# A change to a kernel

A Trainium2 kernel in Tile. Each change is traced through the code before it is run; then its result is given, and at the end why.

## The inputs

From the reference program:

~~~python
D_MODEL = 1024
BATCH = 1
SEQ = 1024
DEPTH = 2
GRID_W = 64
CTX_LEN = 256
N_MIXERS = 2
N_A = (DEPTH + N_MIXERS - 1) // N_MIXERS
N_B = DEPTH // N_MIXERS
LAST_CTX_READER = (DEPTH - 1) - ((DEPTH - 1) % N_MIXERS)
ALPHA = (2 * DEPTH) ** 0.25
BETA = (8 * DEPTH) ** -0.25
GLA_HEADS = 4
GLA_DK = D_MODEL // 2
GLA_DV = D_MODEL
GLA_DK_HEAD = GLA_DK // GLA_HEADS
GLA_DV_HEAD = GLA_DV // GLA_HEADS
GLA_RANK = 16
GLA_GATE_NORM = 16.0
GLA_CHUNK = GRID_W
GLA_Q_SCALE = GLA_DK_HEAD ** -0.5
GLA_CTX_COLS = GLA_DK + GLA_DV + 2 * GLA_RANK
GLA_IN = GLA_CTX_COLS + GLA_DK + GLA_DV
GM_WIDTH = 3 * D_MODEL
GM_GROUPS = 4
GM_CHUNK = 128
GM_ROWS_PER_CHUNK = GM_CHUNK // GRID_W
FFN_HIDDEN = -(-8 * D_MODEL // (3 * 256)) * 256
kernel_name = 'hybrid_gla_gmlp_prefix_dit'
_drawn_inputs = setup_inputs
def setup_inputs(seed: int = 0) -> dict:
    key = jax.random.key(seed)
    ks = jax.random.split(key, 24)
    D = D_MODEL
    def nrm(k, shape, s):
        return jax.random.normal(k, shape, jnp.float32) * s
    return {
        'x': nrm(ks[0], (BATCH, SEQ, D), 1.0),
        'c': nrm(ks[1], (BATCH, D), 1.0),
        'ctx': nrm(ks[2], (BATCH, CTX_LEN, D), 1.0),
        'c_ctx': nrm(ks[3], (D,), 1.0),
        'mod_w': nrm(ks[4], (DEPTH, D, 6 * D), 0.5 * D ** -0.5),
        'mod_b': nrm(ks[5], (DEPTH, 6 * D), 0.02),
        'ln_g': 1.0 + nrm(ks[6], (DEPTH, 2, D), 0.02),
        'ln_b': nrm(ks[7], (DEPTH, 2, D), 0.02),
        'gla_w_in': nrm(ks[8], (N_A, D, GLA_IN), D ** -0.5),
        'gla_w_decay': nrm(ks[9], (N_A, 2, GLA_RANK, GLA_DK), GLA_RANK ** -0.5),
        'gla_b_decay': 1.0 + nrm(ks[10], (N_A, 2, GLA_DK), 0.1),
        'gla_norm_g': 1.0 + nrm(ks[11], (N_A, GLA_DV_HEAD), 0.02),
        'gla_w_out': nrm(ks[12], (N_A, GLA_DV, D), BETA * GLA_DV ** -0.5),
        'gm_w_in': nrm(ks[13], (N_B, D, 2 * GM_WIDTH), D ** -0.5),
        'gm_ln_g': 1.0 + nrm(ks[14], (N_B, GM_WIDTH), 0.02),
        'gm_ln_b': nrm(ks[15], (N_B, GM_WIDTH), 0.02),
        'gm_w_s': nrm(ks[16], (N_B, GM_GROUPS, GM_CHUNK, GM_CHUNK), GM_CHUNK ** -0.5),
        'gm_b_s': 1.0 + nrm(ks[17], (N_B, GM_CHUNK, GM_GROUPS), 0.02),
        'gm_w_out': nrm(ks[18], (N_B, GM_WIDTH, D), BETA * GM_WIDTH ** -0.5),
        'ffn_w_gate': nrm(ks[19], (DEPTH, D, FFN_HIDDEN), D ** -0.5),
        'ffn_w_up': nrm(ks[20], (DEPTH, D, FFN_HIDDEN), D ** -0.5),
        'ffn_w_down': nrm(ks[21], (DEPTH, FFN_HIDDEN, D), BETA * FFN_HIDDEN ** -0.5),
    }
def setup_inputs(seed=0):
    import zlib
    import numpy as np
    out = dict(_drawn_inputs(seed))
    spreads = {}
    factors = {'ctx': 6.738,
     'c_ctx': 8.0,
     'mod_b': 4.215,
     'gla_w_decay': 4.64,
     'gla_b_decay': 8.0,
     'gla_norm_g': 39.487,
     'gm_ln_g': 47.88,
     'gm_ln_b': 50.073,
     'gm_b_s': 51.106}
    for name, (base, spread) in spreads.items():
        noise = np.random.default_rng([zlib.crc32(name.encode()), seed]).standard_normal(out[name].shape)
        drawn = base * np.exp(spread * noise) if base else spread * noise
        out[name] = __import__('jax').numpy.asarray(drawn.astype(out[name].dtype))
    for name, factor in factors.items():
        out[name] = (out[name] * factor).astype(out[name].dtype)
    return out
~~~

## The kernel

This version passes the check below. Parts that the changes do not touch are left out, as marked.

~~~python
import math
from contextlib import ExitStack
import concourse.bass as bass
import concourse.tile as tile
from concourse import mybir
from concourse._compat import with_exitstack
F32 = mybir.dt.float32
F32R = mybir.dt.float32r
U32 = mybir.dt.uint32
NOSYNC = mybir.DependencyInfo(mybir.DependencyClass.NoSync, mybir.DependencyReason.DATA)
AF = mybir.ActivationFunctionType
ALU = mybir.AluOpType
P = 128
D = 1024
NF = D // P
T = 1024
NT = T // P
LC = 256
NH = 4
# ... lines 20 to 24 left out
HID = 2816
NHID = HID // P
GMW = 3072
NGM = GMW // P
# ... lines 29 to 37 left out
FR = 10
BG = 2
EARLY = 4
BGR = 2
FBG = 2
VDEL = 2
LATE = 2
LATES = (2, 0)
LEADF = 2
# ... lines 47 to 52 stand in the diff
TAIL = 3
AHD = 2
FETCH = 2
HEAD = 2
@with_exitstack
def backbone(
    ctx: ExitStack,
    tc: tile.TileContext,
    x, c, ctx_in, c_ctx, mod_w, mod_b, ln_g, ln_b,
    gla_w_in, gla_w_decay, gla_b_decay, gla_norm_g, gla_w_out,
    gm_w_in, gm_ln_g, gm_ln_b, gm_w_s, gm_b_s, gm_w_out,
    ffn_w_gate, ffn_w_up, ffn_w_down,
    cst, tri, msk,
    out,
):
    nc = tc.nc
    V = nc.vector
    S = nc.scalar
    G = nc.gpsimd
    PSUM = bass.MemoryType.PSUM
    DRAM = bass.MemoryType.DRAM
    cp = ctx.enter_context(tc.tile_pool(name="cp", bufs=1))
    rp = ctx.enter_context(tc.tile_pool(name="rp", bufs=6))
# ... lines 76 to 82 left out
    dr = ctx.enter_context(tc.tile_pool(name="dr", bufs=1, space=DRAM))
    cnt = [0]
    def nm(s):
        cnt[0] += 1
        return f"{s}_{cnt[0]}"
    def R(shape=(P, D), dt=F32):
        return rp.tile(list(shape), dt, tag="r", name=nm("raw"))
    def W(shape, dt=F32R):
        return wp.tile(list(shape), dt, tag="w", name=nm("w"))
    def Z(shape=(P, D), dt=F32, name="z"):
        return zp.tile(list(shape), dt, tag="z", name=nm(name))
    def SS(shape=(P, 512), dt=F32, name="s"):
        return sp.tile(list(shape), dt, tag="s", name=nm(name))
# ... lines 96 to 99 left out
    def PM(shape=(P, 512)):
        return pm.tile(list(shape), F32, tag="pm", name=nm("pm"))
    def PA(shape=(P, 512)):
        return pa.tile(list(shape), F32, tag="pa", name=nm("pa"))
    def f32(ap):
        return ap.bitcast(F32)
    def sub_lo(lo, src, hi):
        V.tensor_tensor(out=lo, in0=src, in1=f32(hi), op=ALU.subtract)
    def mm3(ps, lhs, rhs, first, last):
        nc.tensor.matmul(ps, lhsT=lhs[0], rhs=rhs[0], start=first, stop=False)
        nc.tensor.matmul(ps, lhsT=lhs[0], rhs=rhs[1], start=False, stop=False)
        nc.tensor.matmul(ps, lhsT=lhs[1], rhs=rhs[0], start=False, stop=last)
    def mmf(ps, lhsT, rhs, first=True, last=True):
        nc.tensor.matmul(ps, lhsT=lhsT, rhs=rhs, start=first, stop=last)
# ... lines 114 to 128 left out
    ps = PA()
# ... lines 130 to 135 left out
    def ada_acc(i, n):
        acc = Z(name="ada")
# ... lines 138 to 151 left out
    box = {}
    pending = []
    def background(steps):
        for _ in range(steps):
# ... lines 156 to 162 left out
        ps = PA()
# ... lines 164 to 166 left out
    def ada_row(key, i, n):
        acc = yield from ada_acc(i, n)
# ... lines 169 to 176 left out
        box[key] = d[0, :]
# ... lines 178 to 180 left out
    def next_cols(key, i, s, li, n_sh, n_sc):
        Sc, Bc = col_tile("S" + key), col_tile("B" + key)
# ... lines 183 to 185 left out
        V.tensor_scalar(Sc, Sc, 1.0, None, op0=ALU.add)
        t = TT(name="lb")
        o = 48 + (i * 2 + s) * 8
        V.tensor_tensor(out=t[:, 0:NF], in0=cols1[:, o:o + 8], in1=Sc, op=ALU.mult)
        V.tensor_tensor(out=Bc, in0=Bc, in1=t[:, 0:NF], op=ALU.add)
        V.scalar_tensor_tensor(Sc, Sc, -0.5, cols1[:, 32 + o:40 + o], op0=ALU.mult, op1=ALU.mult)
        box[key] = (Sc, Bc)
# ... lines 193 to 195 left out
    for n in range(2):
        rows, sums = PM(), Z((P, 2, 512), name="ada")
# ... lines 198 to 210 left out
        ps = PA((P, NF, 2))
# ... lines 212 to 225 left out
    ps = PA()
# ... lines 227 to 230 left out
    def make_a(src, Sc, Bc, dst, n):
        w = n * P
        for f in range(NF):
# ... lines 234 to 238 left out
            hi, lo = dst(f)
# ... lines 240 to 249 left out
    def a_dst2(tp):
        half, o = tp // 2, (tp % 2) * 256
        return lambda f: tuple(A[half][p][f // 2][:, f % 2, o:o + 256] for p in range(2))
    def load2(src, tp):
        ts = []
# ... lines 255 to 273 left out
    def w_col(w, c0):
        raw = R((P, NF, P))
        nc.sync.dma_start(raw, w[:, c0:c0 + P].rearrange("(k p) c -> p k c", p=P))
        hi, lo = W((P, NF, P)), W((P, NF, P))
# ... lines 278 to 280 left out
    def w_blk(w, c0):
        his, los = [], []
        for g in range(2):
# ... lines 284 to 286 left out
            hi, lo = W((P, 4, 256)), W((P, 4, 256))
# ... lines 288 to 292 left out
    def w_down(w, j, grow, after=None, early=False):
# ... lines 294 to 297 left out
        G.tensor_tensor(out=raw, in0=raw, in1=grow, op=ALU.mult)
        hi, lo = Z(dt=F32R, name="wd"), Z(dt=F32R, name="wd") if early else W((P, D))
# ... lines 300 to 335 left out
        tc.add_manual_dep(pre.ins, after.ins.name, NOSYNC, reason="table set")
# ... lines 337 to 351 left out
        V.tensor_tensor(out=dst[64:96, :], in0=ps[64:96, :], in1=f32(dst[64:96, :]), op=ALU.subtract)
# ... lines 353 to 356 left out
    for half in range(2):
        ps = PM()
# ... lines 359 to 384 left out
    KQ = {}
    def qk_proj(c0, scale, key, half, ctile=None):
        tiles = KQ.setdefault(key, [None] * 4)
        for q in range(2):
            tiles[half * 2 + q] = Z((P, NH, 256), name=key)
        for h in range(NH):
# ... lines 391 to 393 left out
            for q in range(2):
                dst = tiles[half * 2 + q][:, h, :]
                src = ps[:, q * 256:(q + 1) * 256]
# ... lines 397 to 405 left out
    def v_proj(half, with_ctx):
        for vb in range(NH):
            wb = w_blk(w_in, 512 + vb * 256)
            for tpair in range(half * 2, half * 2 + 2):
# ... lines 410 to 412 left out
                vt = SS((P, 2, 256), name="vt")
# ... lines 414 to 429 left out
    for _ in qk_proj(0, 1.0, "k", 1, kc):
        background(BG)
    ps = PM((P, LC))
    proj_col(ps, wa_v, ac_rhs)
    stack(ASC, ps, LC)
    for _ in v_proj(1, True):
        background(BG)
    def gates(d, stk, o):
        ps = PM()
# ... lines 439 to 441 left out
        after_set(S.activation(u, u, AF.Exp, scale=-1.0), expln)
        S.activation(u, u, AF.Ln, bias=1.0)
        V.scalar_tensor_tensor(u, ps, 0.0, u, op0=ALU.min, op1=ALU.subtract)
        g = Z((P, 2, 512), F32R, "g")
        S.copy(g[:, 0, :], u)
        G.tensor_tensor(out=g[:, 1, :], in0=u, in1=f32(g[:, 0, :]), op=ALU.subtract)
        return g
    def cums(ps, g, h, tmat):
        nc.tensor.matmul(ps, lhsT=g[:, 0, h * P:(h + 1) * P], rhs=tmat, start=True, stop=False)
        nc.tensor.matmul(ps, lhsT=g[:, 1, h * P:(h + 1) * P], rhs=tmat, start=False, stop=True)
# ... lines 452 to 462 left out
    def back_step(t):
        def put(new):
            Sb[t - 1] = new
        def load():
            vt = Z(name="vt")
# ... lines 468 to 471 left out
    def chain(steps):
        def decay(s):
            s["g"] = gates(s["d"], s["stk"], s["o"])
        def keys(s):
            tmat, s["e0"], s["dl"] = ((TFK, 2, 1), (TBK, 0, 128))[s["d"]]
            E = s["E"] = Z((P, 4, 256), name="E")
# ... lines 478 to 493 left out
        def state(s):
            old, new, E = s["old"](), Z((P, NH, 256), name="S"), s["E"]
# ... lines 496 to 515 left out
    def rstd(ss, n, scale, eps, sqrt=False):
        v = TT(name="var")[:, 0:n]
        V.tensor_scalar(v, ss, scale, eps, op0=ALU.mult, op1=ALU.add)
# ... lines 519 to 531 left out
        V.scalar_tensor_tensor(y, w, 3.0, y, op0=ALU.subtract, op1=ALU.mult)
# ... lines 533 to 543 left out
    def stage1(n):
# ... lines 545 to 550 left out
        E = W((P, 8, P), F32)
# ... lines 552 to 557 left out
        V.tensor_tensor(out=Q[:, 1:4:2, :], in0=E[:, 1:4:2, :], in1=kh.to_broadcast([P, 2, P]), op=ALU.mult)
        V.tensor_tensor(out=Q[:, 4:6, :], in0=E[:, 4:6, :], in1=qh.to_broadcast([P, 2, P]), op=ALU.mult)
        G.tensor_tensor(out=Q[:, 6:7, :], in0=E[:, 6:7, :], in1=kh, op=ALU.mult)
# ... lines 561 to 569 left out
        V.tensor_tensor(out=X, in0=px[:, 0, :], in1=diag2, op=ALU.mult)
# ... lines 571 to 573 left out
    def stage3(n):
# ... lines 575 to 583 left out
        vt, po = tk["v"], tk["po"]
# ... lines 585 to 595 left out
        S.activation(junk, oh, AF.Square, accum_out=tk["ssq"][:, h:h + 1])
# ... lines 597 to 602 left out
    def row_tile(src, scale, after=None):
# ... lines 604 to 609 left out
        queue_after(S.activation(row, raw, AF.Copy, scale=scale), after)
# ... lines 611 to 616 left out
        for half in range(2):
# ... lines 618 to 631 left out
    def forward():
        stage0(0)
        for n in range(NS + 2):
# ... lines 635 to 640 left out
                og["first"], og["steps"] = og_ops(OGB[0])
# ... lines 642 to 655 left out
            yield
    steps = ([ctx_step(1, 0), ctx_step(1, 1), ctx_step(0, 0), ctx_step(0, 1)]
             + [back_step(t) for t in range(NT - 1, 0, -1)])
    slots = chain(steps)
    fwd = forward()
    done, item = 0, 0
    for work in (qk_proj(CTX_COLS, Q_SCALE, "q", 1), qk_proj(0, 1.0, "k", 0), v_proj(0, False),
                 qk_proj(CTX_COLS, Q_SCALE, "q", 0)):
        for _ in work:
# ... lines 665 to 668 left out
            if item > 20 - LEADF:
                next(fwd)
            while done < (len(steps) + 3) * item // 20:
                next(slots, None)
                done += 1
            background(BG)
    background(99)
    for _ in fwd:
        pass
    DT0, DT1, MT = PM, PA, PA
    def down_tok(t, lhs, wds):
        res = []
        for ch in range(2):
# ... lines 682 to 685 left out
            res.append(ps)
        return res
    def add_acc(acc, pss):
        for ch in range(2):
            sl = slice(ch * 512, (ch + 1) * 512)
            V.tensor_tensor(out=acc[:, sl], in0=acc[:, sl], in1=pss[ch], op=ALU.add)
    def stats_tok(acc):
        st = kp.tile([P, 2, 6], F32, tag="st", name=nm("st"))
        for ch in range(2):
            V.bn_stats(out=st[:, ch, :], in_=acc[:, ch * 512:(ch + 1) * 512])
        mv = TT(name="mv")
        V.bn_aggr(out=mv[:, 0:2], in_=st)
        return mv[:, 0:1], rstd(mv[:, 1:2], 1, 1.0, LN_EPS, True)
    TB, KR = {}, {}
    def new_op(name):
        TB[name] = [[Z((P, 2, 512), F32R, "t" + name.lower()) for _ in range(2)] for _ in range(2)]
    def turned(src, f):
        ps = MT()
        for t in range(4):
            nc.tensor.transpose(ps[:, t * P:(t + 1) * P], src[t][:, f * P:(f + 1) * P], ident)
        return ps
    def make_first(src, Sc, Bc):
        for g, name in enumerate(("B11", "B21")):
            new_op(name)
            KR[g] = [Z((P, 2, 512), F32, "kr") for _ in range(2)]
            for f in range(4):
                ff = g * 4 + f
                S.activation(KR[g][f // 2][:, f % 2, :], turned(src, ff), AF.Identity,
                             scale=Sc[:, ff:ff + 1], bias=Bc[:, ff:ff + 1])
                if f % 2:
                    hi, lo = [TB[name][p][f // 2] for p in range(2)]
                    S.copy(hi, KR[g][f // 2])
# ... lines 718 to 757 stand in the diff
    P3, P4 = ("S4", "B22", 2), ("A22", "T4", 1)
    P5, P6, P7 = ("S1", "T1", 2), ("S2", "T2", 1), ("S3", "T3", 1)
    PROD = [P1, P5, P6, P2, P7, P3, P4]
    REST = [P5, P6, P7, P3, P4]
    def w_ops(first, second, split, lead):
        a11, a12 = first()
        add = ALU.add
        yield split(a11)
        if lead:
            yield split(a12)
        a21, a22 = second()
        G.tensor_tensor(out=a11, in0=a11, in1=a21, op=add)
        V.tensor_tensor(out=a21, in0=a21, in1=a22, op=add)
        yield split(a21)
        V.tensor_tensor(out=a21, in0=a11, in1=a22, op=add)
        yield split(a21)
        if not lead:
            yield split(a12)
        G.tensor_tensor(out=a12, in0=a12, in1=a21, op=add)
        yield split(a11)
        yield split(a12)
        yield split(a22)
    slow = []
    def hp():
        return tc.high_priority(30)
    def step():
        if slow:
            slow[0] -= 1
            if slow[0] < 0:
                slow[0] = slow[2] - 1
                if next(slow[1], 1) == 1:
                    slow.clear()
    def run_units(units, lead):
        gens = [u[0](True) for u in units[:lead]] or [units[0][0](False)]
        rs, xss = [{} for _ in units], [{} for _ in units]
        def preload(n, src):
            xss[n][1] = units[n][2](1)
            for d, q in zip(xss[n][1], src):
                if units[n][4]:
                    nc.tensor.matmul(d, lhsT=t_op("B11", 0, 0)[:, 0:P], rhs=t_op("B11", 0, 0), start=True, stop=True)
                box["p1"] = S.copy(d, q)
        def prod(n, p, op):
            _, product, acc_of, _, _ = units[n]
            xs, r = xss[n], rs[n]
            new = p[2] not in xs
            if new:
                xs[p[2]] = acc_of(p[2])
            product(xs[p[2]], op, p[1], new)
            step()
            def piece(k):
                r[k] = [SS(name=k) for _ in xs[p[2]]]
                for d, q in zip(r[k], xs[p[2]]):
                    S.copy(d, q)
            with hp():
                if p is P1:
                    if n < lead:
                        piece("p1")
                    else:
                        preload(n, xs[0])
                elif p is P5:
                    piece("e")
                elif p is P6:
                    piece("u2")
# ... lines 821 to 854 stand in the diff
            raws = []
            def load():
                for g in range(2):
                    raw = R((P, 4, 256))
                    nc.sync.dma_start(
                        raw, w[g * 512:(g + 1) * 512, c0:c0 + 256].rearrange("(k p) c -> p k c", p=P))
                    raws.append(raw)
                return [raw[:, :, 0:P] for raw in raws]
            return w_ops(load, lambda: [raw[:, :, P:256] for raw in raws], split, lead)
        def split(src):
            op = W((P, 2, 4, P))
            S.copy(op[:, 0], src)
            sub_lo(op[:, 1], src, op[:, 0])
            return op
        def product(ps, op, i, first):
            for kt in range(4):
                for n, (a, b) in enumerate(((0, 0), (0, 1), (1, 0))):
                    nc.tensor.matmul(ps[0], lhsT=op[:, a, kt, :], rhs=t_op(i, kt, b),
                                     start=first and kt == 0 and n == 0, stop=kt == 3 and n == 2,
                                     skip_group_check=True)
# ... lines 875 to 890 stand in the diff
        mul(V, half(ga, 1), t)
# ... lines 892 to 911 stand in the diff
            mean, y = stats_tok(a)
            if t in NV:
                V.tensor_scalar(a, a, mean, y, op0=ALU.subtract, op1=ALU.mult)
                return
            my = TT(name="my")[:, 0:1]
            V.scalar_tensor_tensor(my, mean, -1.0, y, op0=ALU.mult, op1=ALU.mult)
# ... lines 918 to 926 stand in the diff
        def norm(a, t):
            mean, y = stats_tok(a)
            cuts = 2 if t == NT - 1 else 1
            for n in range(cuts):
                w = D // cuts
                sl = slice(n * w, (n + 1) * w)
                V.scalar_tensor_tensor(a[:, sl], a[:, sl], mean, grow[:, sl], op0=ALU.subtract, op1=ALU.mult)
                V.scalar_tensor_tensor(a[:, sl], a[:, sl], y, brow[:, sl], op0=ALU.mult, op1=ALU.add)
                nc.sync.dma_start(out[0, t * P:(t + 1) * P, sl], a[:, sl])
        return norm, lambda half: iter(())
    def last_block(run, js, finish, units):
        run(js, range(4), True)
        first = finish(0)
        for n, t in enumerate(range(4, NT)):
            next(first, None)
            if n == 0:
                next(units, None)
            run(js, [t], True)
        for _ in first:
            pass
        second = finish(1)
        slow.extend([DELAY, second, GAP])
        next(units, None)
        slow.clear()
        for _ in second:
            pass
        for _ in units:
            pass
    def residual(i, s, xn_d):
        def start(after):
            grow = row_tile(ln_g[i, s], 1.0, after)
            brow = row_tile(ln_b[i, s], 1.0, after)
            yield
            for t in range(NT):
                acc[t] = Z(name="acc")
                queue_after(nc.sync.dma_start(acc[t], xn_d[t * P:(t + 1) * P, :]), after)
                V.scalar_tensor_tensor(acc[t], acc[t], -0.5 * ALPHA, grow, op0=ALU.mult, op1=ALU.mult)
                V.scalar_tensor_tensor(acc[t], brow, ALPHA, acc[t], op0=ALU.mult, op1=ALU.add)
                yield
        return start
    def out_product(n, h_d, w_out, gate, kind, fin, after, start, units):
        sub, add, mul = ALU.subtract, ALU.add, ALU.mult
# ... lines 969 to 972 left out
        def src(k, c, d):
            rows = w_out[d * 512:d * 512 + pairs(d) * 256, c * 512:(c + 1) * 512]
            return rows.rearrange("(s h p) c -> h p s c", h=2, p=P)[k]
        def more(t, k, c, d):
            G.dma_start(t[:, 0:pairs(d)], src(k, c, d), accum_op=add)
        def fetch(p, d):
            m = pairs(d)
            a = R((P, 2, 512), F32R)
            rows = h_d[d * 256:d * 256 + m * P, LEFT[p]].rearrange("(s p) c -> p s c", p=P)
            nc.sync.dma_start(f32(a[:, 0:m]), rows)
            if p in (1, 2, 3):
                head = p == 1 and d < HEAD
                b = R((P, 2, 512)) if head else Z((P, 2, 512), name="wq")
                load = nc.sync.dma_start(b[:, 0:m], src(*{1: (0, 0), 2: (1, 0), 3: (1, 1)}[p], d))
# ... lines 987 to 993 left out
        def prep(p, d, a, b):
            m = pairs(d)
            av, bv = a[:, 0:m], b[:, 0:m]
            head = p == 1 and d < HEAD
            hi_a, hi_b, lo_b = W((P, 2, 512), F32R), W((P, 2, 512), F32R), (W if head else Z)((P, 2, 512), F32R)
            if p in NEG[kind]:
                S.activation(hi_a[:, 0:m], f32(av), AF.Copy, scale=-1.0)
                V.scalar_tensor_tensor(av, f32(av), -1.0, f32(hi_a[:, 0:m]), op0=mul, op1=sub)
            else:
                S.copy(hi_a[:, 0:m], f32(av))
                V.tensor_tensor(out=av, in0=f32(av), in1=f32(hi_a[:, 0:m]), op=sub)
            S.copy(hi_b[:, 0:m], bv)
            sub_lo(lo_b[:, 0:m], bv, hi_b[:, 0:m])
            if p == 2:
                if d < HEAD:
                    raw[1, d] = Z((P, 2, 512), name="wq")
                    nc.sync.dma_start(raw[1, d][:, 0:m], src(0, 0, d))
                more(raw[1, d], 0, 1, d)
            elif p in (5, 6, 3):
# ... lines 1013 to 1015 left out
        loads, ops = [], []
        def operands(k):
            while len(ops) <= min(k + AHD, len(todo) - 1):
                while len(loads) <= min(len(ops) + FETCH, len(todo) - 1):
                    loads.append(fetch(*todo[len(loads)]))
                j = len(ops)
                ops.append(prep(*todo[j], *loads[j]))
            return ops[k]
        def tile_mm(ps, op, d, t, first):
            (ha, la), (hb, lb) = op
            m = pairs(d)
            for s in range(m):
                c = slice(t * P, (t + 1) * P)
                for i, (a, b) in enumerate(((ha, hb), (ha, lb), (la, hb))):
                    nc.tensor.matmul(ps, lhsT=a[:, s, c], rhs=b[:, s, :], start=first and s == 0 and i == 0,
                                     stop=s == m - 1 and i == 2, skip_group_check=True)
        banks = {}
        def product(p, x, among=None, done=None, tail=0):
            new = x not in banks
            if new:
                banks[x] = [(PM, PM, PA)[x]() for _ in range(4)]
            k0 = todo.index((p, 0))
            for d in range(nd - tail):
                op = operands(k0 + d)
                for t in range(4):
                    tile_mm(banks[x][t], op, d, t, new and d == 0)
                    if d == nd - 1:
                        done(t, banks[x][t])
                if among is not None:
                    next(among, None)
            if tail:
                last = [operands(k0 + d) for d in range(nd - tail, nd)]
                next(units, None)
                for t in range(4):
                    for d, op in zip(range(nd - tail, nd), last):
                        tile_mm(banks[x][t], op, d, t, False)
                    done(t, banks[x][t])
        grow = row_tile(box[gate], 1.0, after)
        g1, g2 = half(grow, 0), half(grow, 1)
        pz = [Z((P, 2, 512), name="p1") for _ in range(2)]
        p1 = [pz[t // 2][:, t % 2, :] for t in range(4)]
        e, u2 = {}, {}
        def to_acc(t, c, v, op):
            a = half(acc[t], c)
            V.tensor_tensor(out=a, in0=a, in1=v, op=op)
        def tt(o, a, b, op):
# ... lines 1062 to 1071 stand in the diff
        def done6(t, ps):
            if t % 2 == 0:
                u2[t] = Z((P, 2, 512), name="u2")
                u2[t + 1] = u2[t][:, 1, :]
                u2[t] = u2[t][:, 0, :]
            S.copy(u2[t], ps)
        def done3(t, ps):
            tt(u2[t], u2[t], ps, add)
        def done7(t, ps):
            tt(e[t], e[t], ps, add)
        def done4(t, ps):
            c = SS(name="c21")
            tt(c, ps, g1, mul)
            to_acc(4 + t, 0, c, add)
            norm(acc[4 + t], 4 + t)
        def first_half():
            for t in range(4):
                tt(u2[t], u2[t], g2, mul)
                to_acc(t, 1, u2[t], sub)
                norm(acc[t], t)
                yield
            yield from finish(0)
        def rest_half():
            for t in range(4):
                tt(e[t], e[t], g2, mul)
                to_acc(4 + t, 1, e[t], sub)
                yield
        def every(gen, k):
            n = 0
            while True:
                if n % k == 0:
                    next(gen, None)
                n += 1
                yield
        def both(*gens):
            while True:
                for g in gens:
# ... lines 1109 to 1122 stand in the diff
        product(3, 2, None, done3)
        first = first_half()
        product(7, 1, first, done7)
        rest = rest_half()
        next(rest)
        product(4, 1, both(first, rest), done4, TAIL)
        for _ in first:
            pass
        second = finish(1)
        slow.extend([DELAY, second, GAP])
        next(units, None)
        slow.clear()
        for _ in second:
            pass
        for _ in units:
            pass
    xn1 = dr.tile([T, D], F32, name="xn1")
    norm, finish = finish_next(0, 0, "SB1", xn1, box["F"])
    def og_run(ops, ts, last=False):
        lhs, wds, first = ops
        for t in ts:
            pss = down_tok(t, lhs, wds)
            if first:
                xt = R()
                nc.sync.dma_start(xt, x[0, t * P:(t + 1) * P, :])
                acc[t] = Z(name="acc")
                for ch in range(2):
                    sl = slice(ch * 512, (ch + 1) * 512)
                    V.scalar_tensor_tensor(acc[t][:, sl], xt[:, sl], ALPHA, pss[ch], op0=ALU.mult, op1=ALU.add)
            else:
                add_acc(acc[t], pss)
            if last:
                norm(acc[t], t)
# ... lines 1156 to 1171 stand in the diff
                    residual(*ln, xn_d), units)
    h0_d = dr.tile([HID // 2, 7, 512], F32, name="h0_d")
    h1_d = dr.tile([HID // 2, 7, 512], F32, name="h1_d")
    xn2 = dr.tile([T, D], F32, name="xn2")
    xn3 = dr.tile([T, D], F32, name="xn3")
    for _ in og["steps"]:
        pass
    op = og["first"]
    for fs in OGB[1:]:
        nxt, steps = og_ops(fs)
        for t in range(NT):
            og_run(op, [t])
            for _ in range(2 * (t + 1) * len(fs) // NT - 2 * t * len(fs) // NT):
                next(steps)
        op = nxt
# ... lines 1187 to 1189 left out
    gw_in = gm_w_in[0]
    gv_d = dr.tile([T, GMW], F32, name="gv_d")
    gu_d = dr.tile([GMW // 2, 7, 512], F32, name="gu_d")
    NVB = GMW // 512
    gst = cp.tile([P, NT, NVB, 6], F32, name="gst")
    def unit_tok(w, c0, vb):
        def load(g, o):
            raw = R((P, 4, 256))
            nc.sync.dma_start(raw, w[g * 512:(g + 1) * 512, c0 + o:c0 + o + 256].rearrange("(k p) c -> p k c", p=P))
            return raw
        def operands(lead):
            return w_ops(lambda: [load(0, 0), load(1, 0)], lambda: [load(0, 256), load(1, 256)], split, lead)
        def split(src):
            hi, lo = W((P, 4, 256)), W((P, 4, 256))
            S.copy(hi, src)
            sub_lo(lo, src, hi)
            return hi, lo
        def product(ps, op, i, first):
            for h in range(2):
                for q in range(2):
                    o, t = ps[h][:, q * 256:(q + 1) * 256], h * 2 + q
                    for kt in range(4):
                        for n, (a, b) in enumerate(((0, 0), (0, 1), (1, 0))):
# ... lines 1213 to 1241 stand in the diff
    nc.sync.dma_start(bs_col, gm_b_s[0])
    per_g = NGM // GMG
    gm, vhs = {}, {}
    def v_stats():
        for t in range(NT):
            V.bn_aggr(out=mv[:, t, :], in_=gst[:, t])
        V.tensor_scalar(gr[:, 0, :], rstd(mv[:, :, 1], NT, 1.0, LN_EPS, True), -0.5, None, op0=ALU.mult)
        V.scalar_tensor_tensor(gr[:, 1, :], mv[:, :, 0], -1.0, gr[:, 0, :], op0=ALU.mult, op1=ALU.mult)
    def spatial_load(g):
        raw = gm[g] = KK(name="gw")
        nc.sync.dma_start(raw, gm_w_s[0, g])
    def spatial_turn(g):
        ps = PA((P, P))
        nc.tensor.transpose(ps, gm[g], ident)
# ... lines 1256 to 1258 left out
        gm[g] = [wT, dg]
    def spatial_rows(g):
        wT, dg = gm[g]
        ps = PA((P, 2, P))
        mmf(ps[:, 0, :], ones, wT)
        mmf(ps[:, 1, :], ones, dg)
        rows = [KK(name="rows") for _ in range(2)]
        for q in range(2):
            V.tensor_copy(rows[q], ps[:, q, :])
        gm[g] = [wT] + rows
    def v_load(ct):
        vh = vhs[ct] = Z((P, NT, P))
        nc.sync.dma_start(vh, gv_d[:, ct * P:(ct + 1) * P].rearrange("(t p) c -> p t c", p=P))
    def v_norm(ct):
        vh = vhs[ct]
        for t in range(NT):
            S.activation(vh[:, t, :], vh[:, t, :], AF.Identity, scale=gr[:, 0, t:t + 1], bias=gr[:, 1, t:t + 1])
    def ready(u, g):
        if g is not None:
            spatial_turn(g)
        v_norm(2 * u)
        yield
        if g is not None:
            spatial_rows(g)
        v_norm(2 * u + 1)
        yield
    def v_mix(ct, gu):
        wT, rs, rb = gm[ct // per_g]
        vh = vhs.pop(ct)
        bias = KK(name="bias")
        V.scalar_tensor_tensor(bias, rs, cols1[:, 24 + ct:25 + ct], rb,
                               op0=ALU.mult, op1=ALU.add)
        for half in range(2):
            pv = PA((P, 4, P))
            for q in range(4):
                mmf(pv[:, q, :], vh[:, half * 4 + q, :], wT)
            s = SS((P, 4, P), name="sv")
            V.scalar_tensor_tensor(s, pv, cols1[:, ct:ct + 1],
                                   bias.unsqueeze(1).to_broadcast([P, 4, P]), op0=ALU.mult, op1=ALU.add)
            sl = slice(half * 512, (half + 1) * 512)
            G.tensor_tensor(out=gu[:, sl], in0=gu[:, sl], in1=s.rearrange("p a c -> p (a c)"), op=ALU.mult)
    def v_next(u):
        if u == GMW // 256:
            return
        g = 2 * u // per_g if u == 0 else (2 * u + 2) // per_g
        g = g if g not in gm and g < GMG else None
        v_load(2 * u)
        v_load(2 * u + 1)
        if g is not None:
# ... lines 1308 to 1321 stand in the diff
    ffn_down(0, h0_d, "g2", (0, 0), xn1, lambda after: finish_next(0, 1, "SB2", xn2, after), gm_units())
    out_product(NGM // 2, gu_d, gm_w_out[0], "g3", "gm", lambda after: finish_next(1, 0, "SB3", xn3, after),
                box["p1"], residual(0, 1, xn2), ffn_units(1, h1_d, 0))
    ffn_down(1, h1_d, "g4", (1, 0), xn3, finish_out, iter(()))
_INS = ['x', 'c', 'ctx', 'c_ctx', 'mod_w', 'mod_b', 'ln_g', 'ln_b', 'gla_w_in', 'gla_w_decay',
        'gla_b_decay', 'gla_norm_g', 'gla_w_out', 'gm_w_in', 'gm_ln_g', 'gm_ln_b', 'gm_w_s', 'gm_b_s',
        'gm_w_out', 'ffn_w_gate', 'ffn_w_up', 'ffn_w_down']
_OUTS = [((1, T, D), 'float32')]
def _consts():
    import numpy as np
    i = np.arange(P)
    eye = np.eye(P, dtype=np.float32)
# ... lines 1334 to 1345 left out
def kernel(**inputs):
# ... lines 1347 to 1349 left out
    from concourse import mybir as _mybir
    from concourse.bass_utils import run_bass_kernel_spmd as _run
# ... lines 1352 to 1355 left out
    for name, a in given.items():
        a = _np.ascontiguousarray(a)
        arrays[f"in_{name}_dram"] = a
        args.append(nc.dram_tensor(f"in_{name}_dram", a.shape, _mybir.dt.from_np(a.dtype), kind="ExternalInput").ap())
    for i, (shape, dtype) in enumerate(_OUTS):
        dt = _mybir.dt.from_np(_np.dtype(dtype))
        args.append(nc.dram_tensor(f"out_{i}_dram", shape, dt, kind="ExternalOutput").ap())
# ... lines 1363 to 1366 left out
~~~

## The check

Each version is built for the chip and then run in the instruction-level simulator with its race detector on. The run must end, and the outputs must be finite and agree with the reference within bounds. A version can fail by a data race, a semaphore race, a deadlock, NaN or inf, wrong values, a read of memory that it has not written, or a refusal by the build. The simulator fills memory that was never written with NaN and refuses most reads of bytes that still belong to an earlier tile. Tile gives a tile its slot at its first write; tiles of one tag take their slots in the order in which the code first writes them, while other ready work may be reordered; a deadlock over slots is found when the kernel is built.

## Change 1, to the kernel above

~~~diff
--- before.py
+++ after.py
@@ -47,6 +47,7 @@
 AHEAD = 17
 LEAD = 3
 LEADV = 2
+AHEADW = 4
 GAP = 1
 DELAY = 2
 OGB = [[0, 1], [2, 3], [4, 5, 6, 7]]
@@ -718,40 +719,46 @@
                     V.tensor_tensor(out=lo, in0=KR[g][f // 2], in1=f32(hi), op=ALU.subtract)
                     yield
     def make_second(src, Sc, Bc):
-        for name in ("T1", "T2", "T3", "B22", "T4"):
-            TB[name] = [[None] * 2 for _ in range(2)]
+        sub = ALU.subtract
+        kn = [[Z((P, 2, 512), name="kn") for _ in range(2)] for _ in range(2)]
+        def pair(t):
+            return lambda f: t[f // 2][:, f % 2, :]
+        k1, k2, o1, o2 = pair(kn[0]), pair(kn[1]), pair(KR[0]), pair(KR[1])
+        def split(name, f, v, neg=False):
+            if f == 0:
+                TB[name] = [[None] * 2 for _ in range(2)]
+            if f % 2 == 0:
+                for p in range(2):
+                    TB[name][p][f // 2] = Z((P, 2, 512), F32R, "t" + name.lower())
+            hi, lo = [TB[name][p][f // 2][:, f % 2, :] for p in range(2)]
+            if neg:
+                S.activation(hi, v, AF.Copy, scale=-1.0)
+                V.scalar_tensor_tensor(lo, v, -1.0, f32(hi), op0=ALU.mult, op1=sub)
+            else:
+                S.copy(hi, v)
+                V.tensor_tensor(out=lo, in0=v, in1=f32(hi), op=sub)
         for f in range(4):
-            bs = []
-            for g in range(2):
+            for g, k in enumerate((k1, k2)):
                 ff = g * 4 + f
-                bv = SS(name="bv")
-                S.activation(bv, turned(src, ff), AF.Identity, scale=Sc[:, ff:ff + 1], bias=Bc[:, ff:ff + 1])
-                bs.append(bv)
-            k1, k2 = bs
-            o1, o2 = [KR[g][f // 2][:, f % 2, :] for g in range(2)]
-            t1, t2, t3 = [SS(name=n) for n in ("ta", "tb", "tc")]
-            sub = ALU.subtract
-            def split(name, v, e, neg=False):
-                for p in range(2):
-                    if f % 2 == 0:
-                        TB[name][p][f // 2] = Z((P, 2, 512), F32R, "t" + name.lower())
-                hi, lo = [TB[name][p][f // 2][:, f % 2, :] for p in range(2)]
-                if neg:
-                    S.activation(hi, v, AF.Copy, scale=-1.0)
-                    e.scalar_tensor_tensor(lo, v, -1.0, f32(hi), op0=ALU.mult, op1=sub)
-                    return
-                S.copy(hi, v)
-                e.tensor_tensor(out=lo, in0=v, in1=f32(hi), op=sub)
-            V.tensor_tensor(out=t1, in0=o1, in1=k1, op=sub)
-            V.tensor_tensor(out=t2, in0=k2, in1=t1, op=ALU.add)
-            split("T1", t1, V)
-            split("T2", t2, V, True)
-            V.tensor_tensor(out=t3, in0=k2, in1=k1, op=sub)
-            V.tensor_tensor(out=t2, in0=t2, in1=o2, op=sub)
-            split("T3", t3, G)
-            split("B22", k2, G)
-            split("T4", t2, V)
+                S.activation(k(f), turned(src, ff), AF.Identity, scale=Sc[:, ff:ff + 1], bias=Bc[:, ff:ff + 1])
+            V.tensor_tensor(out=o1(f), in0=o1(f), in1=k1(f), op=sub)
+            split("T1", f, o1(f))
             yield
+        for f in range(4):
+            V.tensor_tensor(out=o1(f), in0=k2(f), in1=o1(f), op=ALU.add)
+            split("T2", f, o1(f), True)
+            yield
+        for f in range(4):
+            V.tensor_tensor(out=k1(f), in0=k2(f), in1=k1(f), op=sub)
+            split("T3", f, k1(f))
+        yield
+        for f in range(4):
+            split("B22", f, k2(f))
+        yield
+        for f in range(4):
+            V.tensor_tensor(out=o1(f), in0=o1(f), in1=o2(f), op=sub)
+            split("T4", f, o1(f))
+        yield
     def t_op(i, kt, p):
         return TB[i][p][kt // 2][:, kt % 2, :]
     P1, P2 = ("A11", "B11", 0), ("A12", "B21", 0)
@@ -821,34 +828,47 @@
                 elif p is P7:
                     for d, q in zip(r["e"], xs[1]):
                         V.tensor_tensor(out=d, in0=d, in1=q, op=ALU.add)
+        def ends(n, p):
+            if p is P2:
+                units[n][3][0](xss[n])
+            elif p is P4:
+                units[n][3][1](xss[n], rs[n])
         ops = [next(g) for g in gens]
         yield
         if lead:
-            nxt = []
+            for p in (P1, P2):
+                for n in range(lead):
+                    prod(n, p, ops[n])
+                    ends(n, p)
+                    ops[n] = next(gens[n])
+            yield
             for n in range(lead):
-                prod(n, P1, ops[n])
-                nxt.append(next(gens[n]))
+                preload(n, rs[n]["p1"])
+            new = []
+            if lead < len(units):
+                gens.append(units[lead][0](False))
+            for p in REST:
+                for n in range(lead):
+                    prod(n, p, ops[n])
+                    if p is not P4:
+                        ops[n] = next(gens[n])
+                    elif len(gens) > lead:
+                        new.append(next(gens[lead]))
             for n in range(lead):
-                prod(n, P2, nxt[n])
-            ops = []
-            yield
+                ends(n, P4)
+            ops, gens = new, gens[lead:]
         gen = gens[0]
-        for n, (_, _, _, use, _) in enumerate(units):
-            follow = None
-            if n + 1 < len(units):
-                follow = gens[n + 1] if n + 1 < lead else units[n + 1][0](False)
+        for n in range(lead, len(units)):
+            follow = units[n + 1][0](False) if n + 1 < len(units) else None
             new = []
-            prods = REST if n < lead else PROD
-            while len(ops) < len(prods):
-                ops.append(next(gen))
-            if n < lead:
-                preload(n, rs[n]["p1"])
-            for m, p in enumerate(prods):
+            for m, p in enumerate(PROD):
+                while len(ops) < min(m + AHEADW, len(PROD)):
+                    ops.append(next(gen))
                 prod(n, p, ops[m])
-                if follow is not None and (n + 1 >= lead or m < 5):
+                ends(n, p)
+                if follow is not None and len(ops) == len(PROD):
                     new.append(next(follow))
             ops, gen = new, follow
-            use(xss[n], rs[n])
             yield
     def unit_col(w, c0, use):
         def operands(lead):
@@ -875,16 +895,16 @@
         return operands, product, lambda x: [(PM, PM, PA)[x]()], use, False
     def half(t, w):
         return t[:, w * 512:(w + 1) * 512]
-    def act_blocks(func, ga, gb, xs, r):
+    def act_first(func, ga, xs):
         S.activation(half(ga, 0), xs[0][0], func)
+    def act_rest(func, ga, gb, xs, r):
         V.tensor_tensor(out=half(ga, 1), in0=r["u2"][0], in1=xs[2][0], op=ALU.add)
         S.activation(half(gb, 1), r["e"][0], func, scale=-1.0)
         S.activation(half(ga, 1), half(ga, 1), func)
         S.activation(half(gb, 0), xs[1][0], func, scale=-1.0)
-    def mul_blocks(ga, gb, xs, r):
-        def mul(e, dst, in1):
-            e.tensor_tensor(out=dst, in0=dst, in1=in1, op=ALU.mult)
-        mul(V, half(ga, 0), xs[0][0])
+    def mul(e, dst, in1):
+        e.tensor_tensor(out=dst, in0=dst, in1=in1, op=ALU.mult)
+    def mul_rest(ga, gb, xs, r):
         mul(G, half(gb, 1), r["e"][0])
         t = r["u2"][0]
         V.tensor_tensor(out=t, in0=t, in1=xs[2][0], op=ALU.add)
@@ -892,20 +912,21 @@
         mul(V, half(gb, 0), xs[1][0])
     LEFT = {1: 0, 5: 1, 2: 2, 4: 3, 6: 4, 3: 5, 7: 6}
     NEG = {"ffn": (5, 2, 4), "gm": (5, 3)}
-    def store_hidden(dst, u, ga, gb, kind):
+    def store_hidden(dst, u, ga, gb, kind, last):
+        queue = G if last else nc.sync
         sub, add = ALU.subtract, ALU.add
         (a11, a21), (a12, a22) = [[half(t, w) for w in range(2)] for t in (ga, gb)]
         s7, z = SS(name="hs3"), Z(name="hs")
         s6, s4 = half(z, 0), half(z, 1)
         rows = dst[u * P:(u + 1) * P]
-        nc.sync.dma_start(rows[:, 2:4].rearrange("p a c -> p (a c)"), gb)
+        queue.dma_start(rows[:, 2:4].rearrange("p a c -> p (a c)"), gb)
         G.tensor_tensor(out=s7, in0=a11, in1=a21, op=sub)
-        nc.sync.dma_start(rows[:, 6], s7)
+        queue.dma_start(rows[:, 6], s7)
         G.tensor_tensor(out=a21, in0=a21, in1=a22, op=add if kind == "ffn" else sub)
-        nc.sync.dma_start(rows[:, 0:2].rearrange("p a c -> p (a c)"), ga)
+        queue.dma_start(rows[:, 0:2].rearrange("p a c -> p (a c)"), ga)
         G.tensor_tensor(out=s6, in0=a21, in1=a11, op=sub)
         G.tensor_tensor(out=s4, in0=a12, in1=s6, op=sub if kind == "ffn" else add)
-        nc.sync.dma_start(rows[:, 4:6].rearrange("p a c -> p (a c)"), z)
+        queue.dma_start(rows[:, 4:6].rearrange("p a c -> p (a c)"), z)
     acc = [None] * NT
     def finish_next(i, s, key, xn_d, after):
         def norm(a, t):
@@ -918,9 +939,11 @@
             S.activation(a, a, AF.Identity, scale=y, bias=my)
         def finish(half):
             ts = range(half * 4, half * 4 + 4)
-            yield from (make_first, make_second)[half]([acc[t] for t in ts], *box[key])
-            for t in ts:
-                nc.sync.dma_start(xn_d[t * P:(t + 1) * P, :], acc[t])
+            for n, _ in enumerate((make_first, make_second)[half]([acc[t] for t in ts], *box[key])):
+                if n == 3:
+                    for t in ts:
+                        nc.sync.dma_start(xn_d[t * P:(t + 1) * P, :], acc[t])
+                yield
         return norm, finish
     def finish_out(after):
         grow, brow = row_tile(ln_g[1, 1], -0.5, after), row_tile(ln_b[1, 1], 1.0, after)
@@ -1062,10 +1085,16 @@
             V.tensor_tensor(out=o, in0=a, in1=b, op=op)
         def done1(t, ps):
             queue_after(S.copy(p1[t], ps), after)
+        c11 = {}
         def done2(t, ps):
-            c = SS(name="c11")
-            tt(c, ps, g1, mul)
-            to_acc(t, 0, c, add)
+            c11[t] = SS(name="c11")
+            tt(c11[t], ps, g1, mul)
+        def add11():
+            yield
+            yield
+            for t in range(4):
+                to_acc(t, 0, c11[t], add)
+                yield
         def done5(t, ps):
             e[t] = SS(name="e")
             S.copy(e[t], ps)
@@ -1109,14 +1138,15 @@
                     next(g, None)
                 yield
         res = start(after)
-        product(1, 0, res, done1)
+        spread = every(res, 2)
+        product(1, 0, spread, done1)
         norm, finish = fin(after)
-        product(2, 0, None, done2)
+        product(2, 0, spread, done2)
         banks.pop(0)
         banks[1] = [PM() for _ in range(4)]
         for t in range(4):
             S.copy(banks[1][t], p1[t])
-        product(5, 2, every(res, 2), done5)
+        product(5, 2, both(spread, add11()), done5)
         for _ in res:
             pass
         product(6, 1, None, done6)
@@ -1156,16 +1186,20 @@
     def ffn_units(i, h_d, steps):
         tiles = {}
         def gate(u):
-            def use(xs, r):
+            def first(xs):
                 tiles[u] = [Z(name="gate"), Z(name="gate")]
-                act_blocks(AF.Silu, *tiles[u], xs, r)
-            return unit_col(ffn_w_gate[i], u * 256, use)
+                act_first(AF.Silu, tiles[u][0], xs)
+            def rest(xs, r):
+                act_rest(AF.Silu, *tiles[u], xs, r)
+            return unit_col(ffn_w_gate[i], u * 256, (first, rest))
         def up(u):
-            def use(xs, r):
-                mul_blocks(*tiles[u], xs, r)
-                store_hidden(h_d, u, *tiles[u], "ffn")
+            def first(xs):
+                mul(V, half(tiles[u][0], 0), xs[0][0])
+            def rest(xs, r):
+                mul_rest(*tiles[u], xs, r)
+                store_hidden(h_d, u, *tiles[u], "ffn", u == HID // 256 - 1)
                 background(steps)
-            return unit_col(ffn_w_up[i], u * 256, use)
+            return unit_col(ffn_w_up[i], u * 256, (first, rest))
         return run_units([k(u) for u in range(HID // 256) for k in (gate, up)], LEAD)
     def ffn_down(i, h_d, key, ln, xn_d, fin, units):
         out_product(NHID // 2, h_d, ffn_w_down[i], key, "ffn", fin, box["p1"],
@@ -1213,29 +1247,36 @@
                             nc.tensor.matmul(o, lhsT=t_op(i, kt, b)[:, t * P:(t + 1) * P], rhs=op[a][:, kt, :],
                                              start=first and q == 0 and kt == 0 and n == 0, stop=kt == 3 and n == 2,
                                              skip_group_check=True)
-        def use(xs, r):
+        vts = {}
+        q3 = lambda t: t.rearrange("p (s c) -> p s c", s=2)
+        def tile_of(n, w_):
+            vts[n, w_] = Z((P, 2, 2, 256), name="gv")
+            return vts[n, w_]
+        def done(n, w_):
+            vt = vts[n, w_]
+            t0 = w_ * 4 + n * 2
+            for q in range(2):
+                V.bn_stats(out=gst[:, t0 + q, vb, :], in_=vt[:, q].rearrange("p a c -> p (a c)"))
+            nc.sync.dma_start(
+                gv_d[t0 * P:(t0 + 2) * P, c0 - GMW:c0 - GMW + 512].rearrange("(q p) c -> p q c", p=P),
+                vt.rearrange("p q a c -> p q (a c)"))
+        def first(xs):
             for n in range(2):
-                for w_ in range(2):
-                    vt = Z((P, 2, 2, 256), name="gv")
-                    q3 = lambda t: t.rearrange("p (s c) -> p s c", s=2)
-                    if w_ == 0:
-                        S.activation(vt[:, :, 0, :], q3(xs[0][n]), AF.Gelu)
-                        S.activation(vt[:, :, 1, :], q3(xs[1][n]), AF.Gelu, scale=-1.0)
-                    else:
-                        V.tensor_tensor(out=vt[:, :, 0, :], in0=q3(r["u2"][n]), in1=q3(xs[2][n]), op=ALU.add)
-                        S.activation(vt[:, :, 0, :], vt[:, :, 0, :], AF.Gelu)
-                        S.activation(vt[:, :, 1, :], q3(r["e"][n]), AF.Gelu, scale=-1.0)
-                    t0 = w_ * 4 + n * 2
-                    for q in range(2):
-                        V.bn_stats(out=gst[:, t0 + q, vb, :], in_=vt[:, q].rearrange("p a c -> p (a c)"))
-                    nc.sync.dma_start(
-                        gv_d[t0 * P:(t0 + 2) * P, c0 - GMW:c0 - GMW + 512].rearrange("(q p) c -> p q c", p=P),
-                        vt.rearrange("p q a c -> p q (a c)"))
+                S.activation(tile_of(n, 0)[:, :, 0, :], q3(xs[0][n]), AF.Gelu)
+        def rest(xs, r):
+            for n in range(2):
+                S.activation(vts[n, 0][:, :, 1, :], q3(xs[1][n]), AF.Gelu, scale=-1.0)
+                done(n, 0)
+                vt = tile_of(n, 1)
+                V.tensor_tensor(out=vt[:, :, 0, :], in0=q3(r["u2"][n]), in1=q3(xs[2][n]), op=ALU.add)
+                S.activation(vt[:, :, 0, :], vt[:, :, 0, :], AF.Gelu)
+                S.activation(vt[:, :, 1, :], q3(r["e"][n]), AF.Gelu, scale=-1.0)
+                done(n, 1)
             if vb == NVB - 1:
                 v_stats()
                 v_next(0)
         x1 = PA if vb == 0 else PM
-        return operands, product, lambda x: [(PM, x1, PA)[x]() for _ in range(2)], use, vb == 0
+        return operands, product, lambda x: [(PM, x1, PA)[x]() for _ in range(2)], (first, rest), vb == 0
     mv = cp.tile([P, NT, 2], F32, name="gmv")
     gr = cp.tile([P, 2, NT], F32, name="grs")
     bs_col = cp.tile([P, GMG], F32, name="bs_col")
@@ -1308,14 +1349,17 @@
             spatial_load(g)
         slow.extend([VDEL, ready(u, g), 2])
     def unit_u(u):
-        def use(xs, r):
-            ga, gb = Z(name="gu"), Z(name="gu")
-            act_blocks(AF.Gelu, ga, gb, xs, r)
-            v_mix(2 * u, ga)
-            v_mix(2 * u + 1, gb)
+        tiles = []
+        def first(xs):
+            tiles.extend([Z(name="gu"), Z(name="gu")])
+            act_first(AF.Gelu, tiles[0], xs)
+        def rest(xs, r):
+            act_rest(AF.Gelu, *tiles, xs, r)
+            for n in range(2):
+                v_mix(2 * u + n, tiles[n])
             v_next(u + 1)
-            store_hidden(gu_d, u, ga, gb, "gm")
-        return unit_col(gw_in, u * 256, use)
+            store_hidden(gu_d, u, *tiles, "gm", u == GMW // 256 - 1)
+        return unit_col(gw_in, u * 256, (first, rest))
     def gm_units():
         return run_units([unit_tok(gw_in, GMW + vb * 512, vb) for vb in range(NVB)]
                          + [unit_u(u) for u in range(GMW // 256)], LEADV)
~~~

### Trace

1. The hunks, in order.
- `AHEADW = 4`: new look-ahead constant.
- `make_second`: four tag-`z` tiles `kn`; works in place on `KR[0]`; 11 yields; `turned` still takes PA.
- `run_units`: new `ends`; lead units are interleaved product by product; touches PM, PA, `w`, `s`.
- `act_*`, `mul_*`: split into a part after P2 and a part after P4.
- `store_hidden`: the last unit's stores go on the GpSimd queue.
- `finish`: the `xn_d` stores move to yield index 3.
- `done2`/`add11`: four `c11` tiles (tag `s`) are held, the adds deferred.
- `spread`: `res` is paced over products 1, 2, 5.
- `ffn_units`, `unit_tok`, `unit_u`: `use` becomes `(first, rest)`. `x1 = PA if vb == 0 else PM` is kept.

2. Does `make_second` give the same operands? Before: T1 = o1−k1, T2 = −(k2+T1), T3 = k2−k1, B22 = k2, T4 = (k2+T1)−o2. Now `o1` becomes o1−k1 (split T1), then k2+o1 (split negated, T2). `k1` becomes k2−k1 (T3) after its last use in loop 1. B22 is `k2`, and `o1−o2` is T4. The values match. `f == 0` resets `TB[name]`, and f = 0, 2 allocate both halves before their writes.

3. Does `n == 3` fire in `finish`? `make_first` yields at f = 1, 3 for g = 0, 1: indices 0..3, so it fires on the last. In `make_second` index 3 follows the last `turned`. Each half is stored once, and `for _ in first` and `for _ in second` drain both generators.

4. Operand order. With `lead`, `w_ops` yields A11, A12, S1, S2, S3, S4, A22. P1 uses A11, P2 uses A12 and fetches S1. P5, P6, P7, P3 fetch S2, S3, S4, A22, and P4 uses A22: seven draws. At P4 `new` collects `lead` operands of `gens[lead]`. In the steady loop m = 0 fills `ops` to 4 and m = 3 to 7. `follow` is drawn at m = 3..6, four times, so no generator exceeds 7 draws. The non-lead order A11, S1, S2, A12, S3, S4, A22 matches PROD.

5. PSUM pool sizes. The pool lines are left out, but the passing code bounds them. `product` allocates `[(PM, PM, PA)[x]() for _ in range(4)]`. Each tile accumulates over all `d` and is read only in `done` at the last `d`, so four PM tiles are live together, and four PA tiles in product 5. Each is 512 fp32 columns, 2 KiB. The Trainium skill, "PSUM — Partial Sum Buffer", states 8 banks of 2 KiB per partition. Hence pm ≥ 4, pa ≥ 4 and the sum is at most 8: both have exactly 4 slots.

6. FFN lead, `LEAD = 3`, one bank per accumulator. `xs[0]` takes 3 PM, released by `first` after P2. `preload` takes 3 PM for `xs[1]`; P5 takes 3 PA for `xs[2]`. Both stay within 4. Units run gate0, up0, gate1: up0's `first` multiplies `half(tiles[0][0], 0)`, which gate0's `act_first` wrote one trip before. The `rest` calls keep the same order, so `mul_rest` finds all halves written.

7. gMLP lead, `LEADV = 2`: units are `unit_tok` vb = 0 and vb = 1, two banks per accumulator. Code order after the yield:
- `preload(0, …)`: `units[0][2](1)` with `x1 = PA` takes PA tiles a, b.
- `preload(1, …)`: `x1 = PM` takes two PM tiles.
- P5, n = 0: `acc_of(2)` takes PA c, d; `piece("e")` writes `s` tiles e0.
- P5, n = 1: `acc_of(2)` needs PA e, f; `piece("e")` writes e1 from them.
- P6, n = 0: accumulates into a, b; `piece("u2")` writes u2_0.
- `ends(n, P4)` comes only after all of REST for both units.

Six PA tiles are wanted against four slots. In the passing version unit 0's `use` ran before unit 1's first REST product, so the peak was four.

8. Can reordering free a PA slot before unit 1's P5?
- Tiles c, d are last read in `rest` by `V.tensor_tensor(out=vt[:, :, 0, :], in0=q3(r["u2"][n]), in1=q3(xs[2][n]), op=ALU.add)`, which needs u2_0.
- Tiles a, b are read by the u2_0 copy `S.copy(d, q)` itself, so they cannot be released before that write. P7 and P4 also write a, b after that copy.
- u2_0 and e1 both come from `SS`, tag `s`, and the code writes e1 first. Tiles of one tag are first written in code order, so u2_0 follows e1.
- e1 is a copy of PA e, f, whose first matmul needs a free PA slot.

The cycle is closed: slot for e needs release of one of a to d, which needs u2_0, which follows e1, which needs e. No schedule breaks it, and it does not depend on the sizes of `s`, `w` or `z`.

9. `spread` and `add11`. The definition of `nd` is left out; 11 and 12 blocks in pairs suggest 6. On that count product 1 advances `res` three times (rows, acc0, acc1) and product 2 three more (acc2..acc4). `add11` idles two calls and adds t = 0..3 on calls 3..6 of product 5, each onto an `acc[t]` already loaded and scaled. It fits exactly. Up to four `e` tiles are live beside `c11[3]`; the size of `sp` is not printed.

10. The GpSimd stores are plain fp32 copies from SBUF tiles (`gb`, `s7`, `ga`, `z`) to DRAM, with no PSUM operand and no transpose. The Trainium skill, "DMA: Bandwidth & Descriptors", ties only the plain transpose to the hardware queues, so they are legal. The in-place update of `a21` in `ga` still precedes the store of `ga`, and `h_d` and `gu_d` are pool tiles whose readers Tile orders.

11. Names. The new backbone-level `mul(e, dst, in1)` is shadowed inside `out_product` by `sub, add, mul = ALU…`, where it is only used as an op. `ffn_units.up.first` sees the function. `vts[n, 0]` is created in `first` (after P2) and read in `rest` (after P4). `unit_u.first` fills `tiles` before `rest` unpacks it. No tracing error shows.

12. Weighing. Steps 2 to 4, 6 and 9 to 11 close on values and indices. Extra pressure on `z`, `s` and `w` cannot be summed, and it would end in a slot deadlock too. Step 8 gives a cycle over PA slots in the lead phase of `gm_units`, present on every schedule. The forecast is a deadlock over slots, found when the kernel is built, before any value is computed.

Verdict before the run: it deadlocks (chance of passing: 4 in 100).

### Result

The version deadlocked.

~~~text
DeadlockException: Deadlock detected!
Tile raw_1964_11543 (needed by I-11544, InstDMACopy from kernel.py::1232) is waiting for a slot of tag 'r' of pool 'rp' (bufs=6); all of that tag's slots are held by raw_1899_11127, raw_1900_11129, raw_1903_11135, raw_1904_11137, raw_1956_11466, raw_1957_11468.
If the tiles on a line above must be live at the same time, raise bufs= for their tag or give some of them another tag.
  line 1407, in kernel: with _tile.TileContext(nc) as tc:
~~~

## Trying a fix

Line 1232 is the copy in `load` of `unit_tok`. One such unit reads four `r` tiles: two in `first`, two in `second`, which `w_ops` runs when S1 is drawn. `LEADV` units so want 8 of 6 slots. Held are, in code order, 1899/1900 and 1903/1904 (`first` of both units) and 1956/1957 (`second` of unit 0); 1964 opens unit 1's `second`. Unit 0's `a11`, `a12` and `a22` are needed until S3, S4 and A22, all drawn in REST after unit 1's S1. The line at fault is `ops[n] = next(gens[n])` after P2, with REST interleaved. The FFN holds two per unit, so 6. A repair must finish unit 0 before unit 1's second load; that order also removes step 8's separate PA cycle, which a larger `rp` would leave.

~~~diff
--- before.py
+++ after.py
@@ -837,9 +837,11 @@
         yield
         if lead:
+            wide = not units[0][4]
             for p in (P1, P2):
                 for n in range(lead):
                     prod(n, p, ops[n])
                     ends(n, p)
-                    ops[n] = next(gens[n])
+                    if p is P1 or wide:
+                        ops[n] = next(gens[n])
             yield
             for n in range(lead):
@@ -848,13 +850,16 @@
             if lead < len(units):
                 gens.append(units[lead][0](False))
-            for p in REST:
-                for n in range(lead):
-                    prod(n, p, ops[n])
-                    if p is not P4:
-                        ops[n] = next(gens[n])
-                    elif len(gens) > lead:
-                        new.append(next(gens[lead]))
-            for n in range(lead):
-                ends(n, P4)
+            for group in [range(lead)] if wide else [[n] for n in range(lead)]:
+                if not wide:
+                    ops[group[0]] = next(gens[group[0]])
+                for p in REST:
+                    for n in group:
+                        prod(n, p, ops[n])
+                        if p is not P4:
+                            ops[n] = next(gens[n])
+                        elif len(gens) > lead:
+                            new.append(next(gens[lead]))
+                for n in group:
+                    ends(n, P4)
             ops, gens = new, gens[lead:]
         gen = gens[0]
~~~

Unit 0 now holds four `r` tiles beside unit 1's two. At its P4 unit 2 takes two, and unit 1's `second` two more: 6 of 6 again, with unit 0's last splits earlier in the code. PA peaks at four, since `rest` of unit 0 precedes unit 1's P5. The FFN lead keeps its interleaving. The unprinted sizes of `w`, `s` and `z` remain a risk in later phases, though the FFN lead appears to have passed with similar counts. Chance of passing: 80 in 100.

The patched version passed the check.

The run confirms that the build finds an order and the values agree; the patched version was not run on a chip. The patch cures the fault for the check, giving up the interleaving of REST between the two `unit_tok` lead units. "A repair must finish unit 0" says too much: for tag `r`, drawing unit 0's REST operands first is enough; its products and `ends` matter to PA. Step 8's cycle was not run alone.

## Why change 1 failed

By the check's rule, tiles of one tag are first written in code order. The splits that release unit 0's raw tiles write `w` tiles, and in code they follow unit 1's S1, so they cannot overtake it; that S1 itself waits for `raw_1964`, which closes the cycle. Before the change, `while len(ops) < len(prods)` drew all five REST operands of unit 0 ahead of any of unit 1's.

On a chip. The build stops while the instructions are being ordered, so no program exists and nothing reaches a chip.

The trace in hindsight. The outcome was forecast rightly, by a different cause. Step 8 decided it with a PA cycle in the same lead phase. That cycle recounts correctly (2 + 2 + 2 tiles, 4 slots) but lies behind the reported one: unit 1's P5 uses its S1, whose load never gets a slot. The gap is tag `r`: step 1 left it out of what the `run_units` hunk touches, step 4 counted draws and not raw tiles, and step 12 listed pressure on "`z`, `s` and `w`" although `bufs=6` for `rp` is printed. Steps 5 and 9 inferred pool sizes and `nd`, whose lines are left out, from the printed code. The patched version keeps `spread` and `add11`, which settles step 9's doubt about `sp` for the check.

To carry over. When a change interleaves several operand generators, count the live source tiles per unit for every pool tag against `bufs`, and check whether each holder's last reader must wait, through data or through the order of a tag's first writes, for a tile that needs the next slot. Of two cycles, rank first the one whose blocked tile the other cycle's tile depends on.
